# A change to a kernel

A Trainium2 kernel in raw Bass for eight cores. Each change is traced through the code before it is run; then its result is given, and at the end why.

## The inputs

From the reference program:

~~~python
D_MODEL = 1024
BATCH = 1
SEQ = 128
DEPTH = 2
DEC_BATCH = 1
DEC_SEQ = 512
PAST_LEN = 256
GRID_W = 64
HEAD_DIM = 64
RET_HEADS = 4
RWKV_HEADS = 8
MLSTM_HEADS = 4
RET_W = RET_HEADS * HEAD_DIM
RWKV_W = RWKV_HEADS * HEAD_DIM
MLSTM_W = MLSTM_HEADS * HEAD_DIM
MIX_W = RET_W + RWKV_W + MLSTM_W
RWKV_DECAY_RANK = 64
RWKV_A_RANK = 64
RWKV_GATE_RANK = 128
MLSTM_GATES = 2 * 2 * MLSTM_HEADS
RET_IN = 4 * RET_W
RWKV_IN = 3 * RWKV_W + RWKV_DECAY_RANK + RWKV_A_RANK + RWKV_GATE_RANK
MLSTM_IN = 4 * MLSTM_W + MLSTM_GATES
IN_COLS = RET_IN + RWKV_IN + MLSTM_IN
CHUNK = 128
ROPE_BASE = 10000.0
PEER_HEADS = 8
PEER_NKEYS = 128
PEER_EXPERTS = PEER_NKEYS * PEER_NKEYS
PEER_QDIM = 256
PEER_HALF = PEER_QDIM // 2
PEER_TOPK = 16
PEER_BLOCK = 128
DEEPNORM_ALPHA = (2 * DEPTH) ** 0.25
DEEPNORM_BETA = (8 * DEPTH) ** -0.25
LN_EPS = 1e-5
kernel_name = 'hybrid_ret_rwkv7_mlstm_peer_dit_step'
~~~

The reference program's inputs, by name, type and shape, before any split over the cores:

~~~text
x_prompt: float32 [1, 128, 1024]
x_sample: float32 [1, 512, 1024]
c: float32 [1, 1024]
state_ret: float32 [1, 2, 2, 4, 64, 64]
state_rwkv: float32 [1, 2, 2, 8, 64, 64]
state_mlstm_c: float32 [1, 2, 2, 4, 64, 64]
state_mlstm_n: float32 [1, 2, 2, 4, 64]
state_mlstm_m: float32 [1, 2, 2, 4]
c_ctx: float32 [1024]
w_mod: float32 [2, 1024, 6144]
b_mod: float32 [2, 6144]
w_in: float32 [2, 1024, 3856]
w_out: float32 [2, 1024, 1024]
ret_decay: float32 [2, 2, 4]
ret_gn: float32 [2, 2, 256]
rwkv_mu: float32 [2, 1792]
rwkv_w0: float32 [2, 2, 512]
rwkv_w_up: float32 [2, 2, 64, 512]
rwkv_a0: float32 [2, 2, 512]
rwkv_a_up: float32 [2, 2, 64, 512]
rwkv_g_up: float32 [2, 128, 512]
rwkv_kk: float32 [2, 512]
rwkv_ka: float32 [2, 512]
rwkv_rk: float32 [2, 512]
rwkv_gn: float32 [2, 2, 512]
mlstm_conv: float32 [2, 3, 512]
mlstm_gate_bias: float32 [2, 2, 2, 4]
mlstm_gn: float32 [2, 2, 256]
ln1: float32 [2, 2, 1024]
ln2: float32 [2, 2, 1024]
peer_wq: float32 [2, 1024, 2048]
peer_keys: float32 [2, 8, 2, 128, 128]
peer_u: float32 [2, 16384, 1024]
peer_v: float32 [2, 16384, 1024]
~~~

## The kernel

This version passes the check below. Parts that the changes do not touch are left out, as marked.

~~~python
from contextlib import ExitStack
import concourse.bass as bass
from concourse import mybir
P = 128
D_MODEL = 1024
KC = D_MODEL // P
NT = 4
TOK = NT * P
CORES = 8
LAT_CORES = 6
PRE_CORES = CORES - LAT_CORES
OWN_TILES = NT // 2
# ... lines 13 to 31 left out
NB = 64
DENSE = NT - 1
TD = DENSE * P
NBATCH = TD // NB
GRP = 4
NGRP = P // GRP
NPRM = 46
AHEAD = GRP - 1
# ... lines 40 to 58 left out
    def __init__(self, eng, sem, before=0):
        self.eng, self.sem, self.before, self.n = eng, sem, before, 0
# ... lines 61 to 100 left out
def build(nc, D):
    with ExitStack() as ctx:
# ... lines 103 to 115 left out
        row_loaded = [ctx.enter_context(nc.semaphore(f"row{b}_loaded")) for b in range(BUFS_DENSE + BUFS_OWN)]
# ... lines 117 to 182 left out
def normalise(nc, X, hT, modT, first, PS, ident, nt, hi=None, lo=None, columns=None):
    with Phase(nc, "x_loaded stats_ready var_ready root_ready inv_ready norm_ready turned cols_act cols_dve hi_ready lo_ready " + ("cond_loaded silu_ready b_loaded w0_loaded w1_loaded w2_loaded w3_loaded summed mod_kept cols_ready mod_ready" if columns else "")) as ph:
        S = ph.sem
# ... lines 186 to 194 left out
        def cols(t):
            return slice(t * P, (t + 1) * P)
# ... lines 197 to 201 left out
        with nc.Block() as block:
            @block.sync
            def _(sp):
                if columns:
                    sp.dma_start(cond[:], D["cond"]).then_inc(S("cond_loaded"), 16)
                    sp.dma_start(bcol[:], D["b_modT"][0][:, 0:2 * KC]).then_inc(S("b_loaded"), 16)
                    for n in range(KC):
                        if n >= 4:
                            sp.wait_ge(S("summed"), n - 3)
                        sp.dma_start(wm[:, n % 4, :], part_rows(D, 0, 0, n)).then_inc(S(f"w{n % 4}_loaded"), 16)
# ... lines 212 to 214 left out
            def _(dve):
                def add_mod(n):
                    dve.wait_ge(S(f"w{n % 4}_loaded"), 16 * (n // 4 + 1))
# ... lines 218 to 302 left out
def project_in(nc, D, layer, hh, hl, B, edge, modT, gcol, scond, PS, ident, ones):
# ... lines 304 to 324 left out
    with Phase(nc, "prm_loaded c_loaded zeroed p0_loaded p1_loaded m0_loaded m1_loaded m2_loaded hi_ready split acc_ready raw_ready raw2_ready mixed taken key_ready squared "
                   "sums_ready root_wanted root_ready norm_ready spread_ready spread_read silu_done low_done part_ready part_kept part_turned summed mod_kept "
                   "cols_ready mod_ready gate_in gate_abs gate_exp gate_log dve_step") as ph:
        S = ph.sem
# ... lines 329 to 346 left out
        with nc.Block() as block:
            @block.sync
            def _(sp):
                sp.dma_start(prm[:], D["prm"][layer]).then_inc(S("prm_loaded"), 16)
                for i in range(NP):
# ... lines 352 to 358 left out
                    sp.dma_start(piece(raw, i), given).then_inc(S(f"p{i % 2}_loaded"), 16)
# ... lines 360 to 363 left out
                    if 0 <= n < NM:
# ... lines 365 to 367 left out
                        sp.dma_start(wm[:, n % 3, :], D["w_mod"][layer][kc * P:(kc + 1) * P, part * MOD_W:(part + 1) * MOD_W]).then_inc(S(f"m{n % 3}_loaded"), 16)
# ... lines 369 to 434 left out
            def _(act):
                def high(i):
                    if i >= NP:
                        return
                    act.wait_ge(S(f"p{i % 2}_loaded"), 16 * (i // 2 + 1))
# ... lines 440 to 445 left out
                def after(c):
# ... lines 447 to 454 left out
                    elif c in LOWS:
                        rows, f = ((slice(0, 64), ACT.Tanh), (slice(0, P), ACT.Sigmoid))[c - LOWS[0]]
# ... lines 457 to 508 left out
            def _(dve):
# ... lines 510 to 521 left out
                def add_mod(n):
                    dve.wait_ge(S(f"m{n % 3}_loaded"), 16 * (n // 3 + 1))
# ... lines 524 to 594 left out
HEADS = [(h, h // 2, slice(64 * (h % 2), 64 * (h % 2) + 64), 2 * (h % 2) + h // 2) for h in range(4)]
# ... lines 596 to 636 left out
def rwkv_scan(nc, B, W, PS, ident, ones, keep, units, out_tiles):
# ... lines 638 to 643 left out
    with Phase(nc, "dve_step hist_kept " + " ".join(f"{n}{d}" for n in names.split() for d in range(2))) as ph:
        def S(name, d):
            return ph.sem(f"{name}{d}")
# ... lines 647 to 654 left out
        def where(u, d):
            way, t, half = units[u][d]
            return way, t, half, slice(tile_cols(t), tile_cols(t) + P), t < out_tiles
# ... lines 658 to 662 left out
        with nc.Block() as block:
            @block.tensor
            def _(pe):
                def z_round(u, d):
                    way, t, half, cols, _ = where(u, d)
                    free_side(pe, u, "z", d)
                    c = slice(half * HALF_C, (half + 1) * HALF_C)
# ... lines 670 to 707 left out
                def tail_round(u, d):
# ... lines 709 to 713 left out
                    for j in range(2):
                        c = slice(j * P, (j + 1) * P)
# ... lines 716 to 889 left out
            def _(pool):
                def snapshot(u, d):
                    way, _, half, _, _ = where(u, d)
                    js = slice(2 * half, 2 * half + 2)
# ... lines 894 to 909 left out
            def _(dve):
# ... lines 911 to 931 left out
                def start_state(u, d):
                    way, t, half, _, _ = where(u, d)
                    at = NT - 1 - t if way else t
                    for x in range(2):
                        q = slice(64 * x, 64 * x + 64)
# ... lines 937 to 959 left out
                def finish_unit(u, d):
                    way, t, half, _, out = where(u, d)
                    js = slice(2 * half, 2 * half + 2)
# ... lines 963 to 969 left out
                    for x in range(2):
                        q = slice(64 * x, 64 * x + 64)
# ... lines 972 to 1049 left out
def linear(nc, D, layer, B, keep, PS, ident, ones):
# ... lines 1051 to 1054 left out
    before = [max([v for v in range(u) if units[v][1] == units[u][1]], default=None) for u in range(U)]
    cut = [u for u in range(U) if units[u][0] == NT - 1 and units[u][1] == 1]
    H1 = HD + 1
    with Phase(nc, "loaded zeroed lg_ready dist_ready w_ready filled b_ready c_ready cb_ready cb_read g_ready gl_ready chain_done logs_ready sm_ready cs_ready exp_ready "
                   "turned qk_ready k_turned ku_ready kr_ready v_ready s_ready sc_ready sct_turned sct_ready start_ready start_out start_read out_ready out_read "
                   "state_ready num_ready y_done dve_step") as ph:
        S = ph.sem
# ... lines 1062 to 1082 left out
        def span(d):
            return slice(seen[d][0], seen[d][-1] + 1)
        def cols(t):
            return slice(1 + t * P, 1 + (t + 1) * P)
# ... lines 1087 to 1091 left out
        with nc.Block() as block:
# ... lines 1093 to 1098 left out
            def _(pool):
# ... lines 1100 to 1115 left out
                for d in range(2):
                    fill(pool.tensor_copy(ws[:, d, :, 0:4], bc(fret[:, d, 0, :], 1, NT)))
                    for x in range(2):
                        q = slice(HD * x, HD * x + HD)
# ... lines 1120 to 1132 left out
            def _(pe):
# ... lines 1134 to 1147 left out
                def operand(u, h, key):
                    j, q = h // 2, slice(HD * (h % 2), HD * (h % 2) + HD)
# ... lines 1150 to 1156 left out
                def read_start(u):
# ... lines 1158 to 1163 left out
                    for h in range(8):
                        j, q = h // 2, slice(HD * (h % 2), HD * (h % 2) + HD)
# ... lines 1166 to 1256 left out
            def _(dve):
# ... lines 1258 to 1315 left out
                for x in range(2):
                    q = slice(HD * x, HD * x + HD)
# ... lines 1318 to 1351 left out
def mix_out(nc, D, layer, B, src, dst, gcol, PS, ident, ones, sel=None, own_idx=None, own_loaded=None):
    chan, tokm, prm, Y = B["chan"], B["tokm"], B["prm"], B["Y"]
    SEMS = ("x0_loaded x1_loaded w_loaded wo_loaded rk_step rk_ready sil_ready og_ready gb_made gbs_ready heads_ready centred squared hvar_ready hroot_ready "
# ... lines 1355 to 1358 left out
    with Phase(nc, SEMS) as ph:
        S = ph.sem
# ... lines 1361 to 1368 left out
        with nc.Block() as block:
            @block.sync
            def _(sp):
# ... lines 1372 to 1376 left out
                for t in range(0 if own else min(2, nt)):
                    sp.dma_start(x[:, t, :], src[t]).then_inc(S(f"x{t}_loaded"), 16)
                for t in range(outs):
                    if not own and t + 2 < nt:
                        sp.wait_ge(S("var_ready"), t + 1)
                        sp.dma_start(x[:, t % 2, :], src[t + 2]).then_inc(S(f"x{t % 2}_loaded"), 16)
# ... lines 1383 to 1387 left out
            def _(pool):
# ... lines 1389 to 1391 left out
                for t in range(nt):
                    c = slice(tile_cols(t), tile_cols(t) + P)
# ... lines 1394 to 1427 left out
            def _(pe):
# ... lines 1429 to 1439 left out
                def turn(t):
# ... lines 1441 to 1443 left out
                    for k in range(KC):
                        turned, cols = PS[:, 6 + k // 4, (k % 4) * P:(k % 4 + 1) * P], slice(k * P, (k + 1) * P)
# ... lines 1446 to 1476 left out
            def _(dve):
# ... lines 1478 to 1502 left out
                def second(t):
# ... lines 1504 to 1509 left out
                    dve.wait_ge(own_loaded if own else S(f"x{t % 2}_loaded"), 16 * (t // 2) + 16)
# ... lines 1511 to 1529 left out
def route(nc, D, layer, hh, hl, PS, ident, nt, picks, slots=None, following=None):
    with ExitStack() as ctx:
        iota = tile(nc, ctx, "iota", [P, P])
        with ExitStack() as c2:
# ... lines 1534 to 1538 left out
            with Phase(nc, "e_ready exp_ready slots_ready slots_kept turned dve_step u0_loaded u1_loaded uhi_ready u_split h_ready gelu_ready "
# ... lines 1540 to 1552 left out
def queries_own(nc, D, layer, hT, scores, iota, PS):
    BUFS = 4
    with Phase(nc, "k_loaded acc_ready q_ready s_ready s_read " + " ".join(f"w{b}_loaded" for b in range(BUFS))) as ph:
        S = ph.sem
# ... lines 1557 to 1559 left out
        with nc.Block() as block:
            @block.sync
            def _(sp):
                for g in range(16):
                    if g >= BUFS:
                        sp.wait_ge(S("acc_ready"), g - BUFS + 1)
                    sp.dma_start(wt[:, g % BUFS], D["wq"][layer, g]).then_inc(S(f"w{g % BUFS}_loaded"), 16)
# ... lines 1567 to 1570 left out
            def _(pe):
                def queries_of(g):
                    pe.wait_ge(S(f"w{g % BUFS}_loaded"), 16 * (g // BUFS + 1))
# ... lines 1574 to 1604 left out
def queries(nc, D, layer, hh, hl, scores, iota, PS, nt, modT, scond, ones):
    with Phase(nc, "k_loaded wa_loaded wb_loaded hi_ready split acc_ready q_ready s_ready s_read b_loaded m0_loaded m1_loaded m2_loaded summed mod_kept cols_ready mod_ready") as ph:
        S = ph.sem
# ... lines 1608 to 1614 left out
        with nc.Block() as block:
            @block.sync
            def _(sp):
                sp.dma_start(keys[:], D["keys"][layer]).then_inc(S("k_loaded"), 16)
                sp.dma_start(iota[:], D["c_iota"]).then_inc(S("k_loaded"), 16)
                for i in range(0, 8):
                    for b in range(2):
# ... lines 1622 to 1626 left out
                        if n < KC:
                            if n >= 3:
                                sp.wait_ge(S("summed"), 2 * (n - 2))
                            sp.dma_start(wm[:, n % 3, :], part_rows(D, layer + 1, 0, n)).then_inc(S(f"m{n % 3}_loaded"), 16)
# ... lines 1631 to 1682 left out
            def _(dve):
# ... lines 1684 to 1692 left out
                def add_mod(n):
                    dve.wait_ge(S(f"m{n % 3}_loaded"), 16 * (n // 3 + 1))
# ... lines 1695 to 1719 left out
def top_pairs(nc, D, ph, K, scores, slots, picks, iota, PS, ident, nt, ahead):
    S = ph.sem
    NEG = -3.0e38
    with nc.Block() as block:
        def store_ahead(sp, h):
            sp.wait_ge(S("gelu_ready"), h + 1)
            sp.dma_start(D["ahead"][h], K["ge"][:, h % 4, :]).then_inc(S(f"ahead{h % 4}_stored"), 16)
        @block.sync
        def _(sp):
            if ahead:
                for h in range(NGRP):
                    if h >= 2:
                        sp.wait_ge(S("u_split"), h - 1)
                    sp.dma_start(K["u"][:, h % 2, :], D["ut"][h][:, AHEAD, :]).then_inc(S(f"u{h % 2}_loaded"), 16)
                    if h >= 3:
                        store_ahead(sp, h - 3)
                for h in range(NGRP - 3, NGRP):
                    store_ahead(sp, h)
                for b in range(4):
                    sp.wait_ge(S(f"ahead{b}_stored"), 16 * (NGRP // 4))
        @block.gpsimd
        def _(pool):
            for h in range(NGRP if ahead else 0):
                pool.wait_ge(S("uhi_ready"), h + 1)
                pool.tensor_tensor(K["ul"][:, h % 2].rearrange("p k n -> p (k n)"), K["u"][:, h % 2, :],
                                   K["uh"][:, h % 2].rearrange("p k n -> p (k n)").bitcast(F32), ALU.subtract).then_inc(S("u_split"), 1)
        @block.scalar
        def _(act):
# ... lines 1748 to 1750 left out
            def u_hi(h):
                act.wait_ge(S(f"u{h % 2}_loaded"), 16 * (h // 2 + 1))
                if h >= 2:
                    act.wait_ge(S("h_ready"), h - 1)
                act.activation(K["uh"][:, h % 2].rearrange("p k n -> p (k n)"), K["u"][:, h % 2, :], ACT.Copy).then_inc(S("uhi_ready"), 1)
            if ahead:
                u_hi(0)
                for h in range(NGRP):
                    if h + 1 < NGRP:
                        u_hi(h + 1)
                    act.wait_ge(S("h_ready"), h + 1)
                    if h >= 4:
                        act.wait_ge(S(f"ahead{h % 4}_stored"), 16 * (h // 4))
                    act.activation(K["ge"][:, h % 4, :], PS[:, 1 + h % 2, 0:TD], ACT.Gelu).then_inc(S("gelu_ready"), 1)
# ... lines 1765 to 1851 left out
        def _(pe):
            def turn(t):
                pe.wait_ge(S("slots_ready"), t + 1)
                if t:
                    pe.wait_ge(S("slots_kept"), t)
                for i in range(3):
                    mm = pe.transpose(PS[:, 0, i * P:(i + 1) * P], K["sl"][:, i, :], ident[:])
                mm.then_inc(S("turned"), 1)
            if ahead:
                hh, hl = ahead
                for h in range(NGRP):
                    pe.wait_ge(S("u_split"), h + 1)
                    if h >= 2:
                        pe.wait_ge(S("gelu_ready"), h - 1)
                    n = 0
                    for k in range(KC):
                        for wt, x in ((K["uh"], hh), (K["uh"], hl), (K["ul"], hh)):
                            mm = pe.matmul(PS[:, 1 + h % 2, 0:TD], wt[:, h % 2, k, :], x[:, k, 0:TD], start=(n == 0), stop=(n == 3 * KC - 1))
                            n += 1
                    mm.then_inc(S("h_ready"), 1)
                    if h in TURN_AFTER:
                        turn(TURN_AFTER.index(h))
                for t in range(len(TURN_AFTER), nt - 1):
                    turn(t)
    ph.meet()
def spread(nc, D, slots, iota, PS):
    OCT, SETS, BANKS = 8, 4, 7
    ROUNDS = TD // OCT
    QB = NB // 4
    with Phase(nc, "iota_placed first_ready second_ready gated w_ready w_read s0_stored s1_stored") as ph:
        S = ph.sem
        A, Bh = ph.sb("A", [P, SETS, OCT, P]), ph.sb("Bh", [P, SETS, OCT, P])
        Wt = ph.sb("Wt", [P, 2, P, NB])
        ramp = bc(PS[:, BANKS, 0:P], 1, OCT)
        def of_slots(i, r):
            return bc(slots[:, i, r * OCT:(r + 1) * OCT], 2, P)
        with nc.Block() as block:
            @block.vector
            def _(dve):
                dve.wait_ge(S("iota_placed"), 1)
                for r in range(ROUNDS):
                    if r >= SETS:
                        dve.wait_ge(S("w_ready"), 2 * (r - SETS + 1))
                    dve.tensor_tensor(A[:, r % SETS], of_slots(0, r), ramp, ALU.is_equal).then_inc(S("first_ready"), 1)
                    dve.tensor_tensor(Bh[:, r % SETS], of_slots(1, r), ramp, ALU.is_equal).then_inc(S("second_ready"), 1)
            @block.gpsimd
            def _(pool):
                for r in range(ROUNDS):
                    pool.wait_ge(S("first_ready"), r + 1)
                    pool.tensor_tensor(A[:, r % SETS], A[:, r % SETS], of_slots(2, r), ALU.mult).then_inc(S("gated"), 1)
            @block.tensor
            def _(pe):
                for q in range(2 * ROUNDS):
                    r = q // 2
                    pe.wait_ge(S("gated"), r + 1)
                    pe.wait_ge(S("second_ready"), r + 1)
                    if q >= BANKS:
                        pe.wait_ge(S("w_read"), q - BANKS + 1)
                    for i in range(4):
                        t = 4 * (q % 2) + i
                        mm = pe.matmul(PS[:, q % BANKS, i * P:(i + 1) * P], A[:, r % SETS, t, :], Bh[:, r % SETS, t, :], start=True, stop=True)
                    mm.then_inc(S("w_ready"), 1)
            @block.scalar
            def _(act):
                act.activation(PS[:, BANKS, 0:P], iota[:], ACT.Copy).then_inc(S("iota_placed"), 1)
                for q in range(2 * ROUNDS):
                    n, at = q // QB, 4 * (q % QB)
                    if at == 0 and n >= 2:
                        act.wait_ge(S(f"s{n % 2}_stored"), 16 * (n // 2))
                    act.wait_ge(S("w_ready"), q + 1)
                    act.activation(Wt[:, n % 2, :, at:at + 4], PS[:, q % BANKS, :].rearrange("p (t e) -> p e t", t=4), ACT.Copy).then_inc(S("w_read"), 1)
            @block.sync
            def _(sp):
                for n in range(NBATCH):
                    sp.wait_ge(S("w_read"), (n + 1) * QB)
                    sp.dma_start(D["wts"][n], Wt[:, n % 2]).then_inc(S(f"s{n % 2}_stored"), 16)
                for b in range(2):
                    sp.wait_ge(S(f"s{b}_stored"), 16 * (NBATCH // 2))
        ph.meet()
def experts(nc, D, layer, hh, hl, ffn, hrow, picks, row_loaded, PS):
# ... lines 1932 to 1938 stand in the diff
        u = ph.sb("u", [P, UB, KC * P])
        uh, ul = ph.sb("uh", [P, 2, KC, P], F32R), ph.sb("ul", [P, 2, KC, P], F32R)
        v = ph.sb("v", [P, 2, GRP, D_MODEL])
        vh, vl = ph.sb("vh", [P, 2, D_MODEL], F32R), ph.sb("vl", [P, 2, D_MODEL], F32R)
        g, ga = ph.sb("g", [P, 2, NBATCH, GRP, NB]), ph.sb("ga", [P, 2, TD])
# ... lines 1944 to 1950 stand in the diff
            return HIDDEN.index(t)
        def flat(w):
            return w.rearrange("p k n -> p (k n)")
# ... lines 1954 to 1974 stand in the diff
                    h, n = hid(t), 0
                    pe.wait_ge(S("u_split"), h + 1)
                    if h >= 2:
                        pe.wait_ge(S("gelu_ready"), h - 1)
                    for k in range(KC):
                        for wt, x in ((uh, hh), (uh, hl), (ul, hh)):
                            mm = pe.matmul(PS[:, 6 + h % 2, 0:TD], wt[:, h % 2, k, :], x[:, k, 0:TD], start=(n == 0), stop=(n == 3 * KC - 1))
                            n += 1
                    mm.then_inc(S("h_ready"), 1)
                def outputs(t):
                    pe.wait_ge(S("w_split"), t + 1)
                    pe.wait_ge(S("v_split"), t + 1)
                    for o in range(DENSE):
                        toks, n = slice(o * P, (o + 1) * P), 0
                        for wt, x in ((wh, vh), (wh, vl), (wl, vh)):
                            for c in range(2):
                                mm = pe.matmul(PS[:, 2 * o + c, :], wt[:, t % 2, toks], x[:, t % 2, c * 512:(c + 1) * 512],
                                               start=(t == 0 and n == 0), stop=(t == P - 1 and n == 2))
                            n += 1
                    mm.then_inc(S("tile_done"), 1)
                hidden(0)
                for t in range(P):
                    if t + 1 in HIDDEN:
                        hidden(t + 1)
                    outputs(t)
            @block.scalar
            def _(act):
                def u_hi(t):
                    h = hid(t)
                    act.wait_ge(S(f"u{h % UB}_loaded"), 16 * (h // UB + 1))
                    if h >= 2:
                        act.wait_ge(S("h_ready"), h - 1)
# ... lines 2007 to 2013 stand in the diff
                def gelu(t):
                    h = hid(t)
                    act.wait_ge(S("h_ready"), h + 1)
                    if h >= 2:
                        act.wait_ge(S("wf_ready"), HIDDEN[h - 2] + 1)
                    act.activation(ge[:, h % 2, :], PS[:, 6 + h % 2, 0:TD], ACT.Gelu).then_inc(S("gelu_ready"), 1)
                def w_hi(t):
                    act.wait_ge(S("wf_ready"), t + 1)
                    if t >= 2:
                        act.wait_ge(S("tile_done"), t - 1)
                    act.activation(wh[:, t % 2, :], wf[:, t % 2, :], ACT.Copy).then_inc(S("whi_ready"), 1)
                u_hi(0)
                u_hi(1)
                v_hi(0)
# ... lines 2028 to 2034 stand in the diff
                    if t + 2 in HIDDEN:
                        u_hi(t + 2)
                    if t + 1 in HIDDEN:
                        gelu(t + 1)
                    if t + 1 < P:
                        w_hi(t + 1)
                act.wait_ge(S("tile_done"), P)
                for o in range(OT):
                    act.activation(ffn[:, o // 2, (o % 2) * 512:(o % 2 + 1) * 512], PS[:, o, :], ACT.Copy).then_inc(S("kept"), 1)
                act.wait_ge(S("kept"), OT)
            @block.gpsimd
            def _(pool):
# ... lines 2047 to 2052 stand in the diff
            def _(dve):
                def u_lo(t):
                    h = hid(t)
                    dve.wait_ge(S("uhi_ready"), h + 1)
                    if h >= 2:
                        dve.wait_ge(S("h_ready"), h - 1)
                    dve.tensor_tensor(flat(ul[:, h % 2]), u[:, h % UB, :], flat(uh[:, h % 2]).bitcast(F32), ALU.subtract).then_inc(S("u_split"), 1)
                def v_lo(t):
                    i = t // GRP
                    dve.wait_ge(S("vhi_ready"), t + 1)
                    if t >= 2:
                        dve.wait_ge(S("tile_done"), t - 1)
                    dve.tensor_tensor(vl[:, t % 2, :], v[:, i % 2, t % GRP, :], vh[:, t % 2, :].bitcast(F32), ALU.subtract).then_inc(S("v_split"), 1)
                def weigh(t):
                    i, e = t // GRP, t % GRP
                    if e == LAST:
                        dve.wait_ge(S(f"a{i % 2}_loaded"), 16 * (i // 2 + 1))
                        act = ga[:, i % 2, :]
                    else:
                        dve.wait_ge(S("gelu_ready"), hid(t) + 1)
                        act = ge[:, hid(t) % 2, :]
                    dve.wait_ge(S(f"g{i % 2}_loaded"), 16 * (i // 2 + 1))
                    if t >= 2:
                        dve.wait_ge(S("w_split"), t - 1)
                    dve.tensor_tensor(wf[:, t % 2, :].rearrange("p (n t) -> p n t", t=NB), act.rearrange("p (n t) -> p n t", t=NB),
                                      g[:, i % 2, :, e, :], ALU.mult).then_inc(S("wf_ready"), 1)
                def w_lo(t):
                    dve.wait_ge(S("whi_ready"), t + 1)
                    if t >= 2:
                        dve.wait_ge(S("tile_done"), t - 1)
                    dve.tensor_tensor(wl[:, t % 2, :], wf[:, t % 2, :], wh[:, t % 2, :].bitcast(F32), ALU.subtract).then_inc(S("w_split"), 1)
                expert_numbers(dve, S, Chain(dve, S("dve_step")), W)
                u_lo(0)
                u_lo(1)
                v_lo(0)
                weigh(0)
                w_lo(0)
                for t in range(P):
                    if t + 1 < P:
# ... lines 2092 to 2098 stand in the diff
                        w_lo(t + 1)
                join_sums(dve, S, W)
        ph.meet()
def token_rows(nc, hT, t, hrow, PS, ident):
    with Phase(nc, "turned kept") as ph:
        S = ph.sem
        with nc.Block() as block:
            @block.tensor
            def _(pe):
                for k in range(KC):
                    mm = pe.transpose(PS[:, k // 4, (k % 4) * P:(k % 4 + 1) * P], hT[:, k, t * P:(t + 1) * P], ident[:])
                mm.then_inc(S("turned"), 1)
            @block.scalar
            def _(act):
                act.wait_ge(S("turned"), 1)
                act.activation(hrow[:], PS[:, 0:2, :].rearrange("p b n -> p (b n)"), ACT.Copy).then_inc(S("kept"), 1)
                act.wait_ge(S("kept"), 1)
        ph.meet()
GATHERED = "index_ready dots dots_gelu weight_ready added acc_zero "
def gather_tiles(ph, hrow, picks, out, row_loaded):
    bufs = len(row_loaded)
    W = {n: ph.sb("x_" + n, [P, P]) for n in ("number", "dot", "weight")}
    W |= {"index": ph.sb("x_index", [P, P], U32), "ring": ph.sb("x_ring", [P, bufs, D_MODEL]), "sum": ph.sb("x_sum", [P, D_MODEL])}
    W |= {"hrow": hrow, "picks": picks, "out": out, "bufs": bufs, "row_loaded": row_loaded}
    return W
def fetch_row(pool, S, D, W, n):
    b, free = n % W["bufs"], n - W["bufs"] + 1
    if free > 0:
        pool.wait_ge(S("dots"), min(free, P))
    if free > P:
        pool.wait_ge(S("added"), free - P)
    where = bass.IndirectOffsetOnAxis(W["index"][:, n % P:n % P + 1], 0)
    pool.indirect_dma_start(W["ring"][:, b, :], None, D["pu" if n < P else "pv"], where).then_inc(W["row_loaded"][b], 16)
def expert_numbers(dve, S, ch, W):
    ch(dve.memset(W["dot"][:], 0.0))
    ch(dve.scalar_tensor_tensor(W["number"][:], W["picks"][:, 0, :], float(P), W["picks"][:, 1, :], ALU.mult, ALU.add))
    dve.tensor_copy(W["index"][:], W["number"][:]).then_inc(S("index_ready"), 1)
def dot_gelu(act, S, W):
    act.wait_ge(S("dots"), P)
    act.activation(W["dot"][:], W["dot"][:], ACT.Gelu).then_inc(S("dots_gelu"), 1)
def use_row(dve, S, W, n):
    b = n % W["bufs"]
    row = W["ring"][:, b, :]
    if n == P:
        dve.wait_ge(S("dots_gelu"), 1)
        dve.tensor_tensor(W["weight"][:], W["dot"][:], W["picks"][:, 2, :], ALU.mult).then_inc(S("weight_ready"), 1)
        dve.wait_ge(S("weight_ready"), 1)
        dve.wait_ge(S("acc_zero"), 2)
    dve.wait_ge(W["row_loaded"][b], 16 * (n // W["bufs"] + 1))
    if n < P:
        dve.tensor_tensor_reduce(row, row, W["hrow"][:], 1.0, 0.0, ALU.mult, ALU.add, W["dot"][:, n:n + 1]).then_inc(S("dots"), 1)
    else:
        s = n - P
        acc = (W["out"], W["sum"][:])[s % 2]
        if s >= 2:
            dve.wait_ge(S("added"), s - 1)
        dve.scalar_tensor_tensor(acc, row, W["weight"][:, s:s + 1], acc, ALU.mult, ALU.add).then_inc(S("added"), 1)
def join_sums(dve, S, W):
    dve.wait_ge(S("added"), P)
    dve.tensor_tensor(W["out"], W["out"], W["sum"][:], ALU.add).then_inc(S("added"), 1)
    dve.wait_ge(S("added"), P + 1)
def gathered(nc, D, hrow, picks, out, row_loaded, PS, ident):
    BUFS = len(row_loaded)
    with Phase(nc, "turned kept index_ready zeroed h_hi h_lo one_ready told dots gelu_ready weight_ready added") as ph:
        S = ph.sem
        number, index = ph.sb("x_number", [P, P]), ph.sb("x_index", [P, P], U32)
        second, gate = ph.sb("x_second", [P, P]), ph.sb("x_gate", [P, P])
        ring = ph.sb("x_ring", [P, BUFS, 2 * D_MODEL])
        hi, lo = ph.sb("x_hi", [P, D_MODEL], F32R), ph.sb("x_lo", [P, D_MODEL], F32R)
        one = ph.sb("x_one", [P, P], F32R)
        dot, act_of = ph.sb("x_dot", [P, OWN]), ph.sb("x_act", [P, OWN])
        spot = ph.sb("x_spot", [P, 2, 2 * OWN])
        told = lambda n: PS[:, 2 * (n % 2):2 * (n % 2) + 2, :].rearrange("p b n -> p (b n)")
        sums = PS[0:OWN, 4:6, :]
        u_row = lambda n: ring[:, n % BUFS, 0:D_MODEL]
        v_row = lambda n, c: ring[:, n % BUFS, D_MODEL + c * 512:D_MODEL + (c + 1) * 512]
        with nc.Block() as block:
            @block.gpsimd
            def _(pool):
                pool.memset(spot[:], 0.0).then_inc(S("zeroed"), 1)
# ... lines 2179 to 2226 left out
            def _(act):
# ... lines 2228 to 2234 left out
                for n in range(OWN):
                    act.wait_ge(S("dots"), n + 1)
                    act.activation(act_of[:, n:n + 1], dot[:, n:n + 1], ACT.Gelu).then_inc(S("gelu_ready"), 1)
                    act.wait_ge(S("gelu_ready"), n + 1)
# ... lines 2239 to 2244 left out
        S = ph.sem
# ... lines 2246 to 2367 left out
def layouts(np, I):
# ... lines 2369 to 2381 left out
    A["ut"] = I["peer_u"][0].reshape(P, NGRP, GRP, KC, P).transpose(1, 4, 2, 3, 0)
    A["pu"], A["pv"] = I["peer_u"][0], I["peer_v"][0]
# ... lines 2384 to 2386 left out
SCRATCH = {"x_work": (NT, P, D_MODEL), "x_own": (1, P, D_MODEL), "wts": (NBATCH, P, P, NB), "ahead": (NGRP, P, TD)}
# ... lines 2388 to 2391 left out
    I = {n: np.asarray(a) for n, a in inputs.items()}
# ... lines 2393 to 2395 left out
    D = {n: nc.dram_tensor(n, a.shape, U32 if n == "c_own" else F32, kind="ExternalInput").ap() for n, a in maps[0].items()}
# ... lines 2397 to 2416 left out
~~~

## The check

Each version is built for the chip and then run in the instruction-level simulator with its race detector on. The run must end, and the outputs must be finite and agree with the reference within bounds. A version can fail by a data race, a semaphore race, a deadlock, NaN or inf, wrong values, a read of memory that it has not written, or a refusal by the build. The simulator fills memory that was never written with NaN and refuses most reads of bytes that still belong to an earlier tile.

## Change 1, to the kernel above

~~~diff
--- before.py
+++ after.py
@@ -1932,7 +1932,7 @@
     UB, LAST = 3, GRP - 1
     OT = 2 * DENSE
     HIDDEN = [t for t in range(P) if t % GRP != LAST]
-    SEMS = ("u0_loaded u1_loaded u2_loaded v0_loaded v1_loaded g0_loaded g1_loaded a0_loaded a1_loaded uhi_ready u_split vhi_ready v_split h_ready gelu_ready "
+    SEMS = ("u0_loaded u1_loaded u2_loaded v_begun v0_loaded v1_loaded g0_loaded g1_loaded a0_loaded a1_loaded uhi_ready u_split vhi_ready v_split h_ready gelu_ready "
             "wf_ready whi_ready w_split tile_done kept dve_step ")
     with Phase(nc, SEMS + GATHERED) as ph:
         S = ph.sem
@@ -1944,7 +1944,9 @@
         ge, wf = ph.sb("ge", [P, 2, TD]), ph.sb("wf", [P, 2, TD])
         wh, wl = ph.sb("wh", [P, 2, TD], F32R), ph.sb("wl", [P, 2, TD], F32R)
         W = gather_tiles(ph, hrow, picks, ffn[:, DENSE, :], row_loaded)
-        ROWS = 2
+        LATE = 8
+        def rows_until(t):
+            return max(0, 2 * P * (t - LATE) // (P - LATE))
         ut, wts = D["ut"], D["wts"]
         pv = D["pv"].rearrange("(a e) n -> a e n", a=P)
         def hid(t):
@@ -1954,21 +1956,32 @@
         with nc.Block() as block:
             @block.sync
             def _(sp):
-                for i in range(NGRP):
+                def load_u(t):
+                    h = hid(t)
+                    if h >= UB:
+                        sp.wait_ge(S("u_split"), h - UB + 1)
+                    sp.dma_start(u[:, h % UB, :], ut[t // GRP][:, t % GRP, :]).then_inc(S(f"u{h % UB}_loaded"), 16)
+                def load_table(i):
+                    b, group = i % 2, slice(i * GRP, (i + 1) * GRP)
+                    if i >= 2:
+                        sp.wait_ge(S("wf_ready"), (i - 1) * GRP)
+                    sp.dma_start(g[:, b], wts[:, :, group, :].rearrange("n p e t -> p n e t")).then_inc(S(f"g{b}_loaded"), 16)
+                    sp.dma_start(ga[:, b, :], D["ahead"][i]).then_inc(S(f"a{b}_loaded"), 16)
+                load_u(0)
+                sp.dma_start(v[:, 0, 0:1], pv[:, 0:1, :]).then_inc(S("v_begun"), 16)
+                load_u(1)
+                load_table(0)
+                sp.dma_start(v[:, 0, 1:GRP], pv[:, 1:GRP, :]).then_inc(S("v0_loaded"), 16)
+                load_u(2)
+                for i in range(1, NGRP):
                     b, group = i % 2, slice(i * GRP, (i + 1) * GRP)
                     for t in range(i * GRP, i * GRP + LAST):
-                        h = hid(t)
-                        if h >= UB:
-                            sp.wait_ge(S("u_split"), h - UB + 1)
-                        sp.dma_start(u[:, h % UB, :], ut[i][:, t % GRP, :]).then_inc(S(f"u{h % UB}_loaded"), 16)
+                        load_u(t)
                         if t % GRP == 0:
                             if i >= 2:
                                 sp.wait_ge(S("v_split"), (i - 1) * GRP)
                             sp.dma_start(v[:, b], pv[:, group, :]).then_inc(S(f"v{b}_loaded"), 16)
-                            if i >= 2:
-                                sp.wait_ge(S("wf_ready"), (i - 1) * GRP)
-                            sp.dma_start(g[:, b], wts[:, :, group, :].rearrange("n p e t -> p n e t")).then_inc(S(f"g{b}_loaded"), 16)
-                            sp.dma_start(ga[:, b, :], D["ahead"][i]).then_inc(S(f"a{b}_loaded"), 16)
+                            load_table(i)
             @block.tensor
             def _(pe):
                 def hidden(t):
@@ -2007,7 +2020,10 @@
                     act.activation(flat(uh[:, h % 2]), u[:, h % UB, :], ACT.Copy).then_inc(S("uhi_ready"), 1)
                 def v_hi(t):
                     i = t // GRP
-                    act.wait_ge(S(f"v{i % 2}_loaded"), 16 * (i // 2 + 1))
+                    if t == 0:
+                        act.wait_ge(S("v_begun"), 16)
+                    else:
+                        act.wait_ge(S(f"v{i % 2}_loaded"), 16 * (i // 2 + 1))
                     if t >= 2:
                         act.wait_ge(S("tile_done"), t - 1)
                     act.activation(vh[:, t % 2, :], v[:, i % 2, t % GRP, :], ACT.Copy).then_inc(S("vhi_ready"), 1)
@@ -2028,7 +2044,7 @@
                 gelu(0)
                 w_hi(0)
                 for t in range(P):
-                    if ROWS * t == P:
+                    if t > LATE and rows_until(t) == P:
                         dot_gelu(act, S, W)
                     if t + 1 < P:
                         v_hi(t + 1)
@@ -2047,6 +2063,7 @@
                 for acc in (W["out"], W["sum"][:]):
                     pool.memset(acc, 0.0).then_inc(S("acc_zero"), 1)
                 pool.wait_ge(S("index_ready"), 1)
+                pool.wait_ge(S("v_split"), 1)
                 for n in range(2 * P):
                     fetch_row(pool, S, D, W, n)
             @block.vector
@@ -2092,7 +2109,7 @@
                         v_lo(t + 1)
                     if t + 2 in HIDDEN:
                         u_lo(t + 2)
-                    for n in range(ROWS * t, ROWS * (t + 1)):
+                    for n in range(rows_until(t), rows_until(t + 1)):
                         use_row(dve, S, W, n)
                     if t + 1 < P:
                         weigh(t + 1)
~~~

### Trace

1. The hunks, in order.
 - Hunk 1 adds the semaphore name `v_begun` to `SEMS`.
 - Hunk 2 replaces `ROWS = 2` by `LATE = 8` and `rows_until(t)`.
 - Hunk 3 rewrites the SP queue: helpers `load_u` and `load_table`, a hand-written group 0 with `v[:, 0, 0:1]` on `v_begun` and `v[:, 0, 1:GRP]` on `v0_loaded`, then a loop from i = 1.
 - Hunk 4 makes `v_hi(0)` wait on `v_begun`.
 - Hunk 5 changes the trip of `dot_gelu`.
 - Hunk 6 adds `pool.wait_ge(S("v_split"), 1)` before the fetches.
 - Hunk 7 changes which rows DVE uses in each trip.

2. Semaphore supply. The SEMS string now holds 22 names and `GATHERED` adds 6, giving 28. The phase in `linear` asks for about 40 names under the same outer context, as far as is printed, so 28 is no new maximum. `S("v_begun")` matches the declared spelling. No tile is added, so SBUF is unchanged.

3. Does `rows_until` cover all 256 rows exactly once? It is 256*(t-8)//120, floored at 0.
 - t = 0..8 give 0, so trips 0..7 use no row.
 - t = 9 gives 2, so trip 8 uses rows 0 and 1. t = 10 gives 512//120 = 4.
 - t = 67 gives 15104//120 = 125, t = 68 gives 15360//120 = 128, t = 69 gives 15616//120 = 130.
 - t = 127 gives 30464//120 = 253, t = 128 gives 256.
 Successive ranges share their ends, so rows 0..255 appear once each and in order. `join_sums` waits `added` >= 128, and rows 128..255 supply exactly 128.

4. Does `dot_gelu` run exactly once? The ACT test is `t > LATE and rows_until(t) == P`. The value 128 needs 256*(t-8) in [15360, 15480), which only t = 68 meets. It is neither skipped nor repeated.

5. Could ACT and DVE lock at that point? ACT at the head of trip 68 waits `dots` >= 128. DVE trip 67 uses rows 125..127, the last dots, before `weigh(68)` and `w_lo(68)`. ACT trip 67 has `v_hi(68)`, `u_hi(69)`, `gelu(68)`, `w_hi(68)`. Before its rows, DVE trip 67 needs only `v_lo(68)` and `u_lo(69)`, which need `vhi_ready` and `uhi_ready`, and ACT issues both early in trip 67. `w_hi(68)` needs `wf_ready` 69, from `weigh(68)`, which follows the rows. ACT then meets `dots` 128 and increments `dots_gelu`. DVE trip 68 begins with `v_lo(69)`, which waits for `vhi_ready` 70, and ACT gives that after `dot_gelu`. Row 128 then finds `dots_gelu` at 1. The rows lie on the right side of the GELU and no cycle forms.

6. Ring reuse when some trips take three rows. Pool waits `dots` >= min(free, P), and `added` >= free - P beyond that, with free = n - bufs + 1. DVE waits for row n only when it uses it. Row n's fetch needs only row n - bufs to be consumed, and that stands earlier in DVE order. These counts follow n and not t, so batches of two or three change nothing. For s >= 2, `added` >= s - 1 means sum s - 2 on the same accumulator has finished.

7. Does the late Pool start cause a lock? Pool needs `v_split` 1, which comes from `v_lo(0)`. That needs `vhi_ready` 1, hence `v_begun` 16 and ACT's `u_hi(0)` and `u_hi(1)`. Those need u0 and u1, which SP issues without any wait. DVE issues `expert_numbers`, `u_lo(0)`, `u_lo(1)`, `v_lo(0)`, none of which needs Pool. The two memsets with `acc_zero` come before the new wait. First use of a row is trip 8. Only DVE increments `v_split`, so the wait has one meaning. `index_ready` is still waited before the index is read.

8. The SP prologue: order and destinations.
 - `load_u(0)`, `load_u(1)`, `load_u(2)` have h = 0, 1, 2 < UB, so no wait and separate slots and semaphores u0, u1, u2.
 - i = 1: t = 4, 5, 6 have h = 3, 4, 5 and wait `u_split` 1, 2, 3. Slot 0 is rewritten only after `u_lo(0)` has completed, and `u_lo(0)` waits on `uhi_ready` 1, so ACT has read it too.
 - i = 31: t = 124, 125, 126 have h = 93, 94, 95. In all 96 u loads are issued, as `HIDDEN` requires.
 - Tile 3 of each group has no u load, as the `HIDDEN` list says.
 Tables: `load_table(0)` is in the prologue and 1..31 in the loop. The wait `wf_ready` >= (i-1)*4 for i = 2 is 4, so weigh(0..3) has read g and ga slot 0.

9. The split v load. The source `pv[:, 0:1, :]` is [128, 1, 1024] and the destination `v[:, 0, 0:1]` is [128, 1, 1024]. The second pair is [128, 3, 1024] on both sides. Together they cover tiles 0..3 without overlap. Both are plain fp32 copies from SP, legal on that queue.

10. Can tile 1 be read before it lands? The Trainium skill ("DMA: Bandwidth & Descriptors") says DMAs of one queue are not ordered by issue, only by full counts. So a wait for one piece's full count does not show that a piece issued later has landed. `v_hi(0)` waits `v_begun` 16; `v_hi(1..3)` wait `v0_loaded` 16*(0+1) = 16, the count of the second piece alone. Two separate semaphores carry the two DMAs, so neither can fill the other's count. `v_lo(0)` waits `vhi_ready` 1, which follows `v_begun`; `v_lo(1)` waits `vhi_ready` 2, which follows `v0_loaded`.

11. Do later v counts still match? `v0_loaded` gets 16 in the prologue and 16 for each of i = 2, 4, .... `v_hi(8)` has i = 2 and waits 32: the prologue plus i = 2. For `v1_loaded`, i = 1 gives 16 and `v_hi(4)` waits 16. The rewrite of slot 0 at i = 2 waits `v_split` 4, which implies `v_lo(0..3)` complete and, through `vhi_ready`, both pieces landed and ACT's reads done. Thus the write after write against the `v_begun` DMA is ordered too, and the second `v0_loaded` increment cannot mix with the first wait.

12. Could the changed SP order starve a consumer? In group 0, SP has no wait at all. At i = 2, `load_u(8)` waits `u_split` 4 (`u_lo(4)`, trip 2), then `v_split` 4 and `wf_ready` 4, from trip 2 as well. Trip 2 needs only u(4), v tile 3 and a0, all issued earlier. u(9) is needed at trip 7. From i = 1 onward the DMA order and waits are those of the removed lines.

13. Leftover names. `ROWS` stood in the ACT and DVE loops and both uses are replaced; the other experts lines in view do not name it. `rows_until` and `load_*` are defined before their calls, and `hid` before the block. The code of `ph.meet()`, which must reset `v_begun`, is left out; it handles names generically as far as is seen, and ACT's wait ensures that DMA has completed by then.

14. Weighing. No fault was found in the counts, the ring, the GELU boundary or the prologue. The riskiest new access is ACT's read of `v[:, 0, 0]` under a separate semaphore, with its later overwrite; `act.wait_ge(S("v_begun"), 16)` closes the read, and `sp.wait_ge(S("v_split"), (i - 1) * GRP)` the overwrite. The forecast is a pass, with a small remainder for the unseen Phase code.

Verdict before the run: it passes the check (chance of passing: 94 in 100).

### Result

The version passed the check. It also gave the right result on a Trainium2 chip.

## Why change 1 passed

A near version failed with a semaphore race:

~~~text
SemaphoreRace: Pool (I-19331) waits for semaphore $196 v0_loaded_12527 >= 32, which can be met by SP (I-12573) (incremented it to 16), SP (I-12577) (incremented it to 32) and also by SP (I-12579) (incremented it to 48), SP (I-12580) (incremented it to 64): on hardware the wait may pass after either.
~~~

From that version to this one:

~~~diff
--- before.py
+++ after.py
@@ -1933,5 +1933,5 @@
     OT = 2 * DENSE
     HIDDEN = [t for t in range(P) if t % GRP != LAST]
-    SEMS = ("u0_loaded u1_loaded u2_loaded v0_loaded v1_loaded g0_loaded g1_loaded a0_loaded a1_loaded uhi_ready u_split vhi_ready v_split h_ready gelu_ready "
+    SEMS = ("u0_loaded u1_loaded u2_loaded v_begun v0_loaded v1_loaded g0_loaded g1_loaded a0_loaded a1_loaded uhi_ready u_split vhi_ready v_split h_ready gelu_ready "
             "wf_ready whi_ready w_split tile_done kept dve_step ")
     with Phase(nc, SEMS + GATHERED) as ph:
@@ -1969,11 +1969,9 @@
                     sp.dma_start(ga[:, b, :], D["ahead"][i]).then_inc(S(f"a{b}_loaded"), 16)
                 load_u(0)
-                sp.dma_start(v[:, 0, 0:1], pv[:, 0:1, :]).then_inc(S("v0_loaded"), 16)
+                sp.dma_start(v[:, 0, 0:1], pv[:, 0:1, :]).then_inc(S("v_begun"), 16)
                 load_u(1)
                 load_table(0)
-                for t in range(1, GRP):
-                    sp.dma_start(v[:, 0, t:t + 1], pv[:, t:t + 1, :]).then_inc(S("v0_loaded"), 16)
-                    if t + 1 < LAST:
-                        load_u(t + 1)
+                sp.dma_start(v[:, 0, 1:GRP], pv[:, 1:GRP, :]).then_inc(S("v0_loaded"), 16)
+                load_u(2)
                 for i in range(1, NGRP):
                     b, group = i % 2, slice(i * GRP, (i + 1) * GRP)
@@ -2023,6 +2021,8 @@
                 def v_hi(t):
                     i = t // GRP
-                    landed = t + 1 if i == 0 else i // 2 + (GRP if i % 2 == 0 else 1)
-                    act.wait_ge(S(f"v{i % 2}_loaded"), 16 * landed)
+                    if t == 0:
+                        act.wait_ge(S("v_begun"), 16)
+                    else:
+                        act.wait_ge(S(f"v{i % 2}_loaded"), 16 * (i // 2 + 1))
                     if t >= 2:
                         act.wait_ge(S("tile_done"), t - 1)
@@ -2064,5 +2064,5 @@
                     pool.memset(acc, 0.0).then_inc(S("acc_zero"), 1)
                 pool.wait_ge(S("index_ready"), 1)
-                pool.wait_ge(S("v0_loaded"), 32)
+                pool.wait_ge(S("v_split"), 1)
                 for n in range(2 * P):
                     fetch_row(pool, S, D, W, n)
~~~

The fragile place is group 0 of `v`, which now arrives by two DMAs. SP issues both with no wait between them, so both can be in flight together. The skill page on DMA supplies the rule: each engine posts its own part of the 16, and with two DMAs in flight on one semaphore an intermediate total does not say which has landed.

Here each piece has its own count. `v[:, 0, 0:1]` raises `v_begun`, and `v_hi(0)` waits for its 16. `v[:, 0, 1:GRP]` raises `v0_loaded`, and `v_hi(1)` to `v_hi(3)` wait for its 16. The next raise of `v0_loaded`, at i = 2, stands behind `sp.wait_ge(S("v_split"), (i - 1) * GRP)`, so the count is settled by then.

The near version put four DMAs on `v0_loaded`. Its message names Pool's wait for 32, I-19331, which is `pool.wait_ge(S("v0_loaded"), 32)`. I-12573 and I-12577 were expected to meet it, but I-12579 and I-12580 could as well. The passing version makes Pool wait for `v_split` 1 instead, which only DVE raises. The near version's waits of 32 and 48 in `v_hi(1)` and `v_hi(2)` likely had the same fault, though the message names only Pool's wait; `v_hi(3)` asked for 64, the total of all four.

The trace in hindsight. The forecast was right. Steps 10 and 11 decided it: one DMA per semaphore in group 0, and the i = 2 reload ordered behind `v_split` 4. Step 7 covered the Pool wait that the near version got wrong.

Two details are inexact. Step 2 says `linear` asks for "about 40 names"; the printed string holds 36, still above 28. Step 12 says trip 2 "needs only u(4), v tile 3 and a0"; `weigh(3)` also waits for `g0_loaded`, and `load_table(0)` issues that DMA earlier.

The row split (trip 68 for `dot_gelu`, 256 rows) recounts correctly. Step 13 rested on the left-out Phase code; the pass settles that doubt for this version.

To carry over. When one load is split into several DMAs that are in flight together, check that, for every wait on a semaphore they raise, each increment that the wait does not count is ordered after the wait or after the increments that it counts.
